# A change to a kernel

A Trainium2 kernel in raw Bass. Each change is traced through the code before it is run; then its result is given, and at the end why.

## The inputs

From the reference program:

~~~python
D_MODEL = 1024
BATCH = 1
SEQ = 1024
DEPTH = 1
DEC_BATCH = 1
DEC_SEQ = 64
PAST_LEN = 2048
CHUNK = 64
Q_BLOCK = 128
MIX_WIDTH = D_MODEL
DIFF_WIDTH = MIX_WIDTH // 2
SB_WIDTH = MIX_WIDTH - DIFF_WIDTH
DIFF_HEADS = 4
DIFF_QK_DIM = 64
DIFF_V_DIM = DIFF_WIDTH // DIFF_HEADS
DIFF_QK_WIDTH = DIFF_HEADS * 2 * DIFF_QK_DIM
SB_HEADS = 8
SB_HEAD_DIM = SB_WIDTH // SB_HEADS
IN_WIDTH = 2 * DIFF_QK_WIDTH + DIFF_WIDTH + 3 * SB_WIDTH
D_FF = -(-8 * D_MODEL // (3 * 256)) * 256
RMS_EPS = 1e-6
NEG_INF = -1e30
kernel_name = 'hymba_diff_stickbreak_stream_step'
_drawn_inputs = setup_inputs
def setup_inputs(seed: int = 0) -> dict:
    key = jax.random.key(seed)
    ks = jax.random.split(key, 20)
    f32 = jnp.float32
    nrm = lambda k, shape, scale: jax.random.normal(k, shape, f32) * scale
    return {
        'x_prompt': nrm(ks[0], (BATCH, SEQ, D_MODEL), 1.0),
        'x_sample': nrm(ks[1], (DEC_BATCH, DEC_SEQ, D_MODEL), 1.0),
        'cache_diff_k': nrm(ks[2], (DEPTH, DEC_BATCH, PAST_LEN, DIFF_HEADS, 2 * DIFF_QK_DIM), 1.0),
        'cache_diff_v': nrm(ks[3], (DEPTH, DEC_BATCH, PAST_LEN, DIFF_HEADS, DIFF_V_DIM), 1.0),
        'cache_sb_k': nrm(ks[4], (DEPTH, DEC_BATCH, PAST_LEN, SB_HEADS, SB_HEAD_DIM), 1.0),
        'cache_sb_v': nrm(ks[5], (DEPTH, DEC_BATCH, PAST_LEN, SB_HEADS, SB_HEAD_DIM), 1.0),
        'norm_attn_g': 1.0 + nrm(ks[6], (DEPTH, D_MODEL), 0.02),
        'w_in': nrm(ks[7], (DEPTH, D_MODEL, IN_WIDTH), D_MODEL ** -0.5),
        'lambda_q1': nrm(ks[8], (DEPTH, DIFF_QK_DIM), 0.1),
        'lambda_k1': nrm(ks[9], (DEPTH, DIFF_QK_DIM), 0.1),
        'lambda_q2': nrm(ks[10], (DEPTH, DIFF_QK_DIM), 0.1),
        'lambda_k2': nrm(ks[11], (DEPTH, DIFF_QK_DIM), 0.1),
        'diff_subln_g': 1.0 + nrm(ks[12], (DEPTH, DIFF_V_DIM), 0.02),
        'w_out': nrm(ks[13], (DEPTH, MIX_WIDTH, D_MODEL), MIX_WIDTH ** -0.5),
        'norm_ffn_g': 1.0 + nrm(ks[14], (DEPTH, D_MODEL), 0.02),
        'w_gate': nrm(ks[15], (DEPTH, D_MODEL, D_FF), D_MODEL ** -0.5),
        'w_up': nrm(ks[16], (DEPTH, D_MODEL, D_FF), D_MODEL ** -0.5),
        'w_down': nrm(ks[17], (DEPTH, D_FF, D_MODEL), D_FF ** -0.5),
        'norm_final_g': 1.0 + nrm(ks[18], (D_MODEL,), 0.02),
    }
def setup_inputs(seed=0):
    import zlib
    import numpy as np
    out = dict(_drawn_inputs(seed))
    spreads = {}
    factors = {'norm_attn_g': 2.734,
     'lambda_k1': 8.0,
     'lambda_q2': 8.0,
     'diff_subln_g': 6.046,
     'norm_ffn_g': 4.566,
     'norm_final_g': 8.402,
     'cache_diff_k': 8.0,
     'cache_diff_v': 8.0}
    for name, (base, spread) in spreads.items():
        noise = np.random.default_rng([zlib.crc32(name.encode()), seed]).standard_normal(out[name].shape)
        drawn = base * np.exp(spread * noise) if base else spread * noise
        out[name] = __import__('jax').numpy.asarray(drawn.astype(out[name].dtype))
    for name, factor in factors.items():
        out[name] = (out[name] * factor).astype(out[name].dtype)
    return out
~~~

## The kernel

This version passes the check below. Parts that the changes do not touch are left out, as marked.

~~~python
import itertools
import math
from contextlib import ExitStack
import concourse.bass as bass
from concourse import mybir
F32 = mybir.dt.float32
F32R = mybir.dt.float32r
ALU = mybir.AluOpType
ACT = mybir.ActivationFunctionType
AX = mybir.AxisListType
P = 128
CHUNK = 64
EPS = 1e-6
# ... lines 14 to 19 stand in the diff
    n = seq // P
    return [i for r in range(n // 2) for i in (r, n // 2 + r)] + [n]
# ... lines 22 to 24 left out
def norm_rows_act(nc, act, src, junk, sumsq, done, count):
    if count:
        act.wait_ge(done, count)
    nc.scalar.activation(junk, src, ACT.Square, accum_out=sumsq).then_inc(done, 1)
# ... lines 29 to 32 left out
def project(nc, t):
    dec, seq = t["dec"], t["seq"]
    tiles = token_tiles(seq, dec)
    NT = len(tiles)
    D = t["x_prompt"].shape[1]
    KD = D // P
    HK = KD // 2
    HT = seq // 2
    TT = HT // P
    order = list(range(TT)) + [NT - 1] + list(range(TT, NT - 1))
    rows = [tiles[i] for i in order]
    SAMPLE = TT
    NPROD = 7
    NG = t["w_in"].shape[1] // (2 * BANK)
    M = NPROD * NG
# ... lines 48 to 51 left out
    for _ in range(NG - 1):
        b11, b21, b12, b22, t2 = PLACES[-1]
        PLACES.append((b11, t2, b12, b21, b22))
    n_parts = [[("n", p, j) for j in range(2)] for p in range(TT + 1)]
    later = [(side, n) for n in range(4, M) for side in "ab"]
# ... lines 57 to 65 stand in the diff
    copy_order = [("p1", 0, r) for r in range(TT)]
    copy_order += [x for g in range(NG) for x in
                   ([("p1", g, r) for r in range(TT)] if g else []) + [("sample", 2 * g)] +
                   [("p5", g, r) for r in range(TT)] + [("sample", 2 * g + 1)]]
    high, low, sum_of, copy_of = ({what: n + 1 for n, what in enumerate(order_of)}
                                  for order_of in (high_order, low_order, sum_order, copy_order))
    with ExitStack() as ctx:
        def sbuf(name, shape, dtype=F32):
            return ctx.enter_context(nc.sbuf_tensor(name, shape, dtype))
        def psum(name, shape):
            return ctx.enter_context(nc.psum_tensor(name, shape, F32))
        def sem(name):
            return ctx.enter_context(nc.semaphore(name))
        a_raw = sbuf("a_raw", [P, 7, HK, HT])
# ... lines 80 to 86 left out
        s_out = t["s_out"]
# ... lines 88 to 95 left out
        ps_s = psum("ps_s", [P, 3, BANK])
# ... lines 97 to 99 left out
        g_loaded = sem("g_loaded")
# ... lines 101 to 103 left out
        turned = sem("turned")
        n_raw = sem("n_raw")
        highs_done = sem("highs_done")
        lows_done = sem("lows_done")
# ... lines 108 to 111 left out
        summed = sem("summed")
        steps_cleared = sem("steps_cleared")
        steps_loaded, steps_stored = t["steps_loaded"], t["steps_stored"]
        steps_made = sem("steps_made")
        stored = t["stored"]
# ... lines 117 to 122 stand in the diff
        def factors(n):
            g, q = divmod(n, NPROD)
            b11, b21, b12, b22, t2 = (w_raw[:, s] for s in PLACES[g])
            return ((a11, b11), (a12, b21), (s1, b11), (s2, t2), (s3, b12), (a22, b21), (s4, b22))[q]
        def landed(g, b):
# ... lines 128 to 137 left out
        def adds(n, r, last=True):
# ... lines 139 to 141 left out
        def wait_product(eng, n):
            eng.wait_ge(projected, done(n, TT - 1))
# ... lines 144 to 151 left out
        def _(sp):
# ... lines 153 to 175 left out
            for p in range(NT):
                if p:
                    load_x(p)
                if p == 0:
                    sp.dma_start(g_sb, t["norm_attn_g"].partition_broadcast(P)).then_inc(g_loaded, 16)
                for part in ((0,), (1, 2, 3))[p] if p < 2 else ():
                    k = slice(2 * (part % 2), 2 * (part % 2) + 2)
                    c = t["groups"][0] * BANK
                    sp.dma_start(w_raw[:, part // 2, k], w_in[:, 2 * part:2 * part + 2, c:c + BANK]) \
                        .then_inc(w_first_loaded[part], 16)
# ... lines 186 to 220 stand in the diff
                    load_w(g + 1, 1)
                    load_w(g + 1, 2)
                    load_w(g + 1, 3)
                if g == 0:
# ... lines 225 to 233 stand in the diff
        @block.gpsimd
        def _(pool):
            for p in range(NT):
                n = rows[p][1]
# ... lines 238 to 262 left out
        def _(act):
# ... lines 264 to 297 left out
            def store(g, upper, r):
                act.wait_ge(added, adds(NPROD * g + (5 if upper else 6), r))
                if g == TURNED:
                    dst = t["queries_T"][1 - upper][r * P:(r + 1) * P, upper * HT:(upper + 1) * HT]
                else:
                    dst = t["proj_out"][2 * g + 1 - upper][0][upper * HT + r * P:upper * HT + (r + 1) * P, :]
                act.dma_start(dst, out_sb[:, r]).then_inc(stored[r], 16)
# ... lines 305 to 309 left out
            def high_a(n, cols=slice(None)):
                wait_product(act, n - 2)
                nc.scalar.copy(slot(n)[0][:, :, cols], factors(n)[0][:, :, cols]).then_inc(highs_done, 1)
            def high_b(n):
# ... lines 314 to 317 left out
                else:
                    act.wait_ge(*landed(g, {0: 0, 1: 1, 6: 3}[q]))
                nc.scalar.copy(slot(n)[2], factors(n)[1]).then_inc(highs_done, 1)
# ... lines 321 to 326 stand in the diff
            turned_out(0)
            square(1)
# ... lines 329 to 360 left out
            for n in range(2, M):
                g, q = divmod(n, NPROD)
                for r in range(TT):
                    if q == 0:
                        copy_1(g, r)
# ... lines 366 to 372 stand in the diff
                if n + 2 < M:
                    if n + 2 in (4, 6):
# ... lines 375 to 381 left out
        def _(dve):
# ... lines 383 to 391 left out
            def low_n(p):
                t0, n = rows[p]
                for j in range(2):
                    dve.wait_ge(highs_done, high["n", p, j])
                    if p == SAMPLE:
                        hi, lo = (s_parts[:, j * HK:(j + 1) * HK, a:a + n] for a in (0, n))
                    else:
                        hi, lo = (x[:, :, t0:t0 + n] for x in slot(j)[0:2])
# ... lines 400 to 459 left out
            def add(n, r):
# ... lines 461 to 474 left out
                elif q == 4:
                    dve.wait_ge(added, adds(n - 1, r))
                    if g:
                        dve.wait_ge(stored[r], 32 * g)
# ... lines 479 to 484 left out
                else:
# ... lines 486 to 491 stand in the diff
            norm(0)
# ... lines 493 to 496 left out
            for k in (2, 3):
                nc.vector.tensor_copy(slot(0)[2][:, k], w_raw[:, 0, k]).then_inc(lows_done, 1)
            for k in (2, 3):
                dve.wait_ge(lows_done, low["own", k])
                _, _, hi, lo = slot(0)
# ... lines 502 to 543 left out
            low_sum(3, 3)
            sum_3()
# ... lines 546 to 554 stand in the diff
                    low_a(n + 2, ("a", n + 2))
                    low_b(n + 2)
# ... lines 557 to 563 left out
                if n == 8:
                    dve.wait_ge(g_loaded, 80)
                    for j in range(2):
                        nc.vector.tensor_tensor_reduce(lam_prod[:, j], lambdas[:, 2 * j], lambdas[:, 2 * j + 1], 1.0, 0.0,
                                                       ALU.mult, ALU.add, t["lam"][:, j:j + 1]).then_inc(t["lam_dve"], 1)
        @block.tensor
        def _(pe):
            def turn(p, j):
                n = rows[p][1]
                pe.wait_ge(normed, p + 1)
                if p:
                    pe.wait_ge(n_raw, 2 * (p - 1) + j + 1)
                out = ps_s[:, j].rearrange("p (k n) -> p k n", n=P)
# ... lines 577 to 582 stand in the diff
                cols = slice(r * P, (r + 1) * P)
                if n // NPROD == TURNED:
# ... lines 585 to 640 left out
            for n in range(2, M):
                g, q = divmod(n, NPROD)
                for r in range(TT):
                    if r == TT - 1 and q in (0, 1, 4, 6):
                        multiply_sample(n)
                    if n in (2, 3):
                        pe.wait_ge(lows_done, low[("s1", "s2")[n - 2], r])
                    if r == 0:
                        pe.wait_ge(lows_done, low["b", n])
                    res = free_bank(n, r)
                    for k in range(HK):
                        if n == 2 and r == 0 and k == 2:
                            turn(8, 0)
# ... lines 654 to 659 stand in the diff
    landed = t["m_loaded"][i % 2]
    sp.dma_start(t["md"][0:n, i % 2], t["mixed"][t0:t0 + n, 0:half]).then_inc(landed, 16)
    sp.dma_start(t["ms_raw"][:, i % 2, :, 0:n],
                 t["mixedT"].rearrange("(k p) n -> p k n", p=P)[:, :, t0:t0 + n]).then_inc(landed, 16)
    if t0 == t["seq"]:
        sp.dma_start(t["m1"], t["mixed1"][t0:t0 + n, :]).then_inc(landed, 16)
def norm_heads_dve(nc, dve, t, i):
    NT = t["seq"] // P + 1
# ... lines 668 to 695 left out
    NT = t["seq"] // P + 1
# ... lines 697 to 701 left out
def attend(nc, t):
    seq, dec, past = t["seq"], t["dec"], t["past"]
    NU, ND, SPU = 8, 4, 5
    NSTEP, SB0 = NU * SPU, ND * SPU
    LIVE = past + dec
    KW = seq + LIVE
    NB = seq // P
# ... lines 709 to 716 stand in the diff
    RAW, RING, ZS, AT, LAG, POS = 6, 4, 4, 4, 2, 5
    SCORE, EXP, JOIN = 3, 2, 1
    PP = 4 * P
# ... lines 720 to 726 stand in the diff
        return SPU - 1 if is_diff(x) else 2
    def is_sample(x):
        return x % SPU == sample_place(x)
    def is_diff(x):
        return x < SB0
    def parts(x):
# ... lines 733 to 736 left out
    def segments(n):
        ends = list(range(BANK, n, BANK)) + [n]
# ... lines 739 to 749 left out
    def groups(x):
        sizes = (4, 4, 3, 3, 3) if is_sample(x) else (3, 3, 3) if is_diff(x) else (4, 4, 4, 4, 2)
        ends = list(itertools.accumulate(sizes))
# ... lines 753 to 763 left out
    pieces = [("q", "new", 0, 0), ("k", "new", 0, 0), ("q", "new", PP, PP), ("k", "new", PP, PP),
              ("qk", "sample", 0, seq + past)]
    pieces += [("k", "cache", r, seq + r) for r in range(0, past, PP)]
    assert len(pieces) == PREPS
# ... lines 768 to 774 stand in the diff
    vpieces = [("new", r, PP, r // P) for r in range(0, seq, PP)]
    vpieces += [("cache", r, PP, NB + r // P) for r in range(0, past, PP)] + [("sample", 0, dec, VT - 1)]
    assert len(vpieces) == VPIECES
# ... lines 778 to 787 left out
        for s, slots in enumerate(SLICES):
# ... lines 789 to 796 left out
        for kind, table in (("prep", prep_at), ("shift", shift_at), ("wout", wout_at)):
# ... lines 798 to 803 left out
    def q_scale(u):
        return QSCALE / SLOPES[u] if u < ND else QSCALE
    def source(u, kind, where):
        side = "d" if u < ND else "s"
        return t[f"{where}_{side}{kind}"][:, (u % ND) * P:(u % ND + 1) * P]
# ... lines 809 to 817 stand in the diff
        if kind == "prep":
            return 2 if pieces[piece[1]][0] == "qk" else 1
# ... lines 820 to 824 left out
    for e, (kind, piece) in enumerate(raw_list):
        raw_landed.append((raw_landed[e - RAW] if e >= RAW else 0) + 16 * raw_loads(kind, piece))
    t["raw_final"] = {slot_of(e): raw_landed[e] for e in range(len(raw_list))}
    with ExitStack() as ctx:
        def sbuf(name, shape, dtype=F32):
            return ctx.enter_context(nc.sbuf_tensor(name, shape, dtype))
        def psum(name, shape):
# ... lines 832 to 849 stand in the diff
        lam = t["lam"]
        z_arena = sbuf("z", [P, ZS, SLOT])
# ... lines 852 to 864 left out
        raw_loaded = t["raw_loaded"]
# ... lines 866 to 872 left out
        zeroed = sem("zeroed")
        tables = sem("tables")
        near_done = sem("near_done")
        lowest_scaled = sem("lowest_scaled")
# ... lines 877 to 881 left out
        prep_lo = sem("prep_lo")
        scored = sem("scored")
        biased = sem("biased")
# ... lines 885 to 901 left out
        def _(sp):
            def load_raw(e):
# ... lines 904 to 920 left out
                slot, landed = raw[:, slot_of(e)], raw_loaded[slot_of(e)]
# ... lines 922 to 924 left out
                elif kind == "prep":
                    u, j = piece
                    what, where, r, _ = pieces[j]
# ... lines 928 to 930 left out
                    elif what == "q":
                        src = t["queries_T"][u // ND][u % ND * P:(u % ND + 1) * P, r:r + PP]
                        sp.dma_start(slot.rearrange("p a b -> p (a b)"), src).then_inc(landed, 16)
                    else:
                        src = source(u, what, where)[r:r + PP, :].rearrange("(i p) n -> p i n", p=P)
                        sp.dma_start(slot, src).then_inc(landed, 16)
                else:
                    u, j = piece
                    where, r, rows, _ = vpieces[j]
                    src = source(u, "v", where)
                    if where == "sample":
# ... lines 942 to 948 stand in the diff
                            .then_inc(landed, 16)
                    else:
                        sp.dma_start(slot, src[r - 1:r + PP - 1, :].rearrange("(i p) n -> p i n", p=P)) \
                            .then_inc(landed, 16)
            def load_values(u):
                if u >= 2:
                    sp.wait_ge(a_used, grp0[SPU * (u - 1)])
                for j, (where, r, rows, place) in enumerate(vpieces):
                    landed = v_near[u % 2] if j < 2 else v_far[u % 2]
                    src = source(u, "v", where)[r:r + rows, :]
                    if u >= ND and where == "cache":
                        src = t["cache_steps"][r:r + rows, (u - ND) * P:(u - ND + 1) * P]
                    if rows >= P:
                        sp.dma_start(v[u % 2][:, place:place + rows // P],
                                     src.rearrange("(i p) n -> p i n", p=P)).then_inc(landed, 16)
                    else:
                        sp.dma_start(v[u % 2][0:rows, place], src).then_inc(landed, 16)
                if u >= ND:
                    if u >= ND + 2:
                        sp.wait_ge(o_done, SPU * (u - 1))
                    last = source(u, "v", "new").rearrange("(b p) n -> p n b", p=P)[P - 1]
                    sp.dma_start(v_last[u % 2][:, 0:NB], last, allow_slow_non_contiguous=True).then_inc(v_last_loaded[u % 2], 16)
                    sp.dma_start(v_last[u % 2][:, NB:NB + 1],
                                 source(u, "v", "sample")[dec - 1:dec, :].rearrange("r n -> n r"),
                                 allow_slow_non_contiguous=True) \
                        .then_inc(v_last_loaded[u % 2], 16)
            def store(x, only=None):
                u = x // SPU
                col = u * P
                sp.wait_ge(o_done, x + 1)
                o, landed = o_sb[:, x % 4], o_stored[x % 4]
                for r, (b, _, _) in enumerate(parts(x)):
                    if only is not None and r != only:
                        continue
                    tok = b * P
                    if is_sample(x) and is_diff(x):
                        sp.dma_start(t["mixed"][tok:tok + dec, col:col + P], o[0:dec, 0:P]).then_inc(landed, 16)
                        sp.dma_start(t["mixed1"][tok:tok + dec, col:col + P], o[dec:P, 0:P]).then_inc(landed, 16)
                    elif is_sample(x):
                        row = (u - ND) * P
                        for a in HALVES:
                            sp.dma_start(t["mixedT"][row + a:row + a + CHUNK, tok:tok + dec],
                                         o[a:a + CHUNK, 0:dec]).then_inc(landed, 16)
                    elif is_diff(x):
                        sp.dma_start(t["mixed"][tok:tok + P, col:col + P], o[:, r * P:(r + 1) * P]) \
                            .then_inc(landed, 16)
                    else:
                        row = (u - ND) * P
                        sp.dma_start(t["mixedT"][row:row + P, tok:tok + P], o[:, r * P:(r + 1) * P]) \
                            .then_inc(landed, 16)
            for slot in range(7):
                sp.wait_ge(t["stored"][slot], t["stored_qk"][slot])
# ... lines 1001 to 1003 left out
            for i in iterations:
# ... lines 1005 to 1011 stand in the diff
                if i == NSTEP - 3:
# ... lines 1013 to 1028 left out
        def _(pool):
            nc.gpsimd.memset(lowest[:], 0.0).then_inc(tables, 1)
            nc.gpsimd.iota(near[:], [[-1, seq]], base=seq - P, channel_multiplier=1,
                           allow_small_or_imprecise_dtypes=True).then_inc(tables, 1)
            for k, a in enumerate(HALVES):
# ... lines 1034 to 1039 stand in the diff
                nc.gpsimd.tensor_scalar(lowest[:, x % 4], lowest[:, x % 4], SLOPES[x // SPU], 0.0, ALU.mult,
                                        ALU.add).then_inc(lowest_scaled, 1)
# ... lines 1042 to 1058 left out
                scale_lowest(x)
            make_masks()
# ... lines 1061 to 1067 stand in the diff
                if u >= 2 and j == 0:
                    act.wait_ge(scored, seg0[SPU * (u - 1)])
                if what == "q":
                    e = raw_of["prep", piece]
                    act.wait_ge(raw_loaded[slot_of(e)], raw_landed[e])
                    src = raw[:, slot_of(e)].rearrange("p a b -> p (a b)")
                else:
                    act.wait_ge(prep_turned, turned_count(piece))
                    src = ps_z[:, bank_of["prep", piece] % RING]
                if what == "k":
                    nc.scalar.copy(kT_hi[u % 2][:, place:place + PP], src).then_inc(prep_hi, 1)
                elif what == "q":
                    nc.scalar.activation(qT_hi[u % 2][:, place:place + PP], src, ACT.Copy,
                                         scale=q_scale(u)).then_inc(prep_hi, 1)
# ... lines 1082 to 1086 left out
            def exps(x, j):
# ... lines 1088 to 1090 left out
                if is_sample(x):
                    r, h, n, at, low = 0, 0, LIVE, 0, len(units(x)) - 1
                else:
                    r, h = divmod(j, 2)
                    _, off, n = parts(x)[r]
# ... lines 1096 to 1175 left out
        def _(dve):
            def prepare(piece):
                u, j = piece
                what, _, _, place = pieces[j]
                dve.wait_ge(prep_hi, prep_count(piece))
                if what == "q":
                    src = raw[:, slot_of(raw_of["prep", piece])].rearrange("p a b -> p (a b)")
                else:
                    src = ps_z[:, bank_of["prep", piece] % RING]
                if what == "k":
                    nc.vector.tensor_tensor(kT_lo[u % 2][:, place:place + PP], src,
# ... lines 1187 to 1195 stand in the diff
                        nc.vector.scalar_tensor_tensor(qS_lo[u % 2][part], src[a:a + CHUNK, 0:dec], q_scale(u),
                                                       qS_hi[u % 2][part].bitcast(F32), ALU.mult, ALU.subtract)
                    nc.vector.tensor_tensor(kT_lo[u % 2][:, place:place + dec], src[:, P:P + dec],
                                            kT_hi[u % 2][:, place:place + dec].bitcast(F32),
                                            ALU.subtract).then_inc(prep_lo, 1)
# ... lines 1201 to 1210 left out
            def read_scores(x, j):
                r, a, m, c = units(x)[j]
                b, off, n = parts(x)[r]
# ... lines 1214 to 1294 left out
                nc.vector.tensor_copy(t["wo_hi"][k][:, j * BANK:(j + 1) * BANK],
                                      raw[:, slot_of(e)].rearrange("p a b -> p (a b)")).then_inc(wo_hi_done, 1)
            def low_w_out(n):
# ... lines 1298 to 1300 left out
                nc.vector.tensor_tensor(t["wo_lo"][k][part], raw[:, slot_of(raw_of["wout", n])].rearrange("p a b -> p (a b)"),
                                        t["wo_hi"][k][part].bitcast(F32), ALU.subtract).then_inc(wo_lo_done, 1)
            def negative_lambda():
# ... lines 1304 to 1306 left out
                nc.vector.tensor_scalar(lam[:, 5:6], lam[:, 4:5], -LAM_INIT, None, ALU.add).then_inc(lam_dve, 1)
                dve.wait_ge(lam_dve, 4)
# ... lines 1309 to 1320 stand in the diff
                    dve.wait_ge(lam_dve, 5)
                if i == 0:
# ... lines 1323 to 1344 left out
        def _(pe):
            def release(e):
                if e < RING:
                    return
                kind, what = bank_list[e - RING]
# ... lines 1350 to 1358 left out
            def prepare(piece):
                u, j = piece
                what = pieces[j][0]
# ... lines 1362 to 1369 left out
                for k in range(n):
                    last = nc.tensor.transpose(ps[:, k * P:k * P + m], raw[0:m, slot_of(e), k], t["ident"][0:m, 0:m])
                last.then_inc(prep_turned, 1)
            def score(x, j):
                u = x // SPU
# ... lines 1375 to 1384 stand in the diff
                if is_sample(x):
                    release(e)
                    out = ps_z[:, e % RING, 0:m]
                    k_hi, k_lo = kT_hi[u % 2][:, seq + a:seq + a + m], kT_lo[u % 2][:, seq + a:seq + a + m]
                    nc.tensor.matmul(out, qS_hi[u % 2], k_hi, start=True, stop=False)
                    nc.tensor.matmul(out, qS_hi[u % 2], k_lo, start=False, stop=False)
                    nc.tensor.matmul(out, qS_lo[u % 2], k_hi, start=False, stop=True).then_inc(scored, 1)
                    return
                release(e)
# ... lines 1394 to 1400 stand in the diff
                for h in range(2):
                    nc.tensor.matmul(outs[h], q_hi[h], k_lo[h], start=False, stop=False)
                for h in range(2):
                    nc.tensor.matmul(outs[h], q_lo[h], k_hi[h], start=False, stop=True).then_inc(scored, 1)
# ... lines 1405 to 1418 left out
                    last = nc.tensor.transpose(ps_aT[0:m, G % 2, k], z(x, at, m), t["ident"][:, :])
# ... lines 1420 to 1477 left out
    tiles = [token_tiles(t["seq"], t["dec"])[i] for i in mix_order(t["seq"])]
    NT = len(tiles)
    D = t["x_prompt"].shape[1]
    KD = D // P
    HK = KD // 2
    wo_hi, wo_lo = t["wo_hi"], t["wo_lo"]
    lam = t["lam"]
    with ExitStack() as ctx:
        def sbuf(name, shape, dtype=F32):
            return ctx.enter_context(nc.sbuf_tensor(name, shape, dtype))
# ... lines 1488 to 1510 left out
        g_loaded = sem("g_loaded3")
        combined = t["combined"]
        turned = sem("turned3")
# ... lines 1514 to 1527 left out
        ends = [(k + 1) * P - (TH - t["seq"] // 2) for k in range(NT // 2)]
# ... lines 1529 to 1717 left out
                        last = nc.tensor.transpose(ps_n[:, j, k, 0:n], xn[0:n, c:c + P], t["ident"][0:n, 0:n])
# ... lines 1719 to 1759 left out
    HK = x.shape[1] // 2
    return x[:, 0:HK, 0:P], x[:, HK:, 0:P], x[:, 0:HK, P:], x[:, HK:, P:]
def w_sum_dve(nc, dve, t, k):
    a11, _, a21, a22 = first_blocks(t)
# ... lines 1764 to 1780 left out
    HK, CW = w_hi.shape[1], t["half"] // 2
# ... lines 1782 to 1791 left out
    seq, dec = t["seq"], t["dec"]
    tiles = token_tiles(seq, dec)
    NT, T = len(tiles), seq + dec
    D = t["x_prompt"].shape[1]
    KD = D // P
    HK = KD // 2
# ... lines 1798 to 1802 left out
    NU = NF
    NPROD = 7
    M = NPROD * NU
# ... lines 1806 to 1809 left out
    TT = HT // P
    GROUPS = [range(k, min(k + 4, NP)) for k in range(0, NP, 4)]
    NG = len(GROUPS)
# ... lines 1813 to 1828 left out
        def sbuf(name, shape, dtype=F32):
            return ctx.enter_context(nc.sbuf_tensor(name, shape, dtype))
# ... lines 1831 to 1834 left out
        staging, shared, blocks, raw_n, spare = t["staging"], t["shared"], t["blocks"], t["raw_n"], t["spare"]
# ... lines 1836 to 1915 left out
        raw_loaded = t["raw_loaded"][0:RAWS]
# ... lines 1917 to 1932 left out
        g_loaded = sem("g_loaded4")
# ... lines 1934 to 2449 left out
def encoder_step(nc, t):
    D = t["x_prompt"].shape[1]
    tiles = token_tiles(t["seq"], t["dec"])
    T = t["seq"] + t["dec"]
    with (
        nc.sbuf_tensor("ident", [P, P], F32) as ident,
        nc.sbuf_tensor("neg_half", [P, 4], F32) as neg_half,
        nc.sbuf_tensor("lam", [P, 8], F32) as lam,
        nc.semaphore("lam_dve") as lam_dve,
        nc.sbuf_tensor("staging", [P, 3 * D], F32) as staging,
        nc.sbuf_tensor("shared", [P, 2 * D * D // P], F32R) as shared,
        nc.semaphore("m_loaded0") as m_loaded0,
        nc.semaphore("m_loaded1") as m_loaded1,
        nc.semaphore("pair_loaded0") as pair_loaded0,
        nc.semaphore("pair_loaded1") as pair_loaded1,
        nc.semaphore("parts_split_hi") as n_hi,
        nc.semaphore("parts_split_lo") as n_lo,
        nc.semaphore("part_sums") as sums,
        nc.sbuf_tensor("subln", [P, P], F32) as subln,
        nc.sbuf_tensor("head_stats", [P, 3, 2, t["mixed1"].shape[1] // P], F32) as head_stats,
        ExitStack() as ctx,
    ):
        stored = [ctx.enter_context(nc.semaphore(f"stored{i}")) for i in range(7)]
        raw_loaded = [ctx.enter_context(nc.semaphore(f"raw_loaded{i}")) for i in range(6)]
        o_stored = [ctx.enter_context(nc.semaphore(f"o_stored{i}")) for i in range(4)]
        t.update(lam_dve=lam_dve)
        t.update(ident=ident, neg_half=neg_half, lam=lam, staging=staging, shared=shared)
# ... lines 2477 to 2501 left out
        t["stored_all"] = [96] * 4 + [48] * 2 + [96]
        t["groups"] = [1, 2, 0, 3, 4, 5]
        t["proj_out"] = [t["proj_out"][i] for i in t["groups"]]
        t["cache_steps"] = nc.dram_tensor("cache_steps", (t["past"], half), F32, kind="Internal").ap()
# ... lines 2506 to 2514 stand in the diff
            @block.sync
            def _(sp):
                sp.dma_start(staging[:, 0:D], t["x_prompt"][0:P, :]).then_inc(t["x_first_loaded"], 16)
            @block.gpsimd
            def _(pool):
                nc.gpsimd.memset(ident[:], 0.0).then_inc(cleared, 1)
                nc.gpsimd.memset(neg_half[:], -0.5).then_inc(cleared, 1)
                pool.wait_ge(cleared, 2)
# ... lines 2523 to 2530 stand in the diff
        WIDTH = HK * TH
        with (
            nc.sbuf_tensor("blocks", [P, 5 * WIDTH], F32) as blocks,
            nc.sbuf_tensor("parts_early", [P, 6 * WIDTH], F32R) as parts_early,
            nc.psum_tensor("ps_feed", [P, 4, 2, BANK], F32) as ps,
        ):
# ... lines 2537 to 2550 left out
            at = 6 * WIDTH + 2 * HK * P
# ... lines 2552 to 2566 left out
    seq, dec, past, D = xp.shape[1], xs.shape[1], ck.shape[2], xp.shape[2]
# ... lines 2568 to 2581 left out
        rows = seq if "prompt" in name else dec
        shape = out_shapes.get(name, (rows, half))
# ... lines 2584 to 2591 left out
        for kind in "kv":
# ... lines 2593 to 2609 left out
~~~

## The check

Each version is built for the chip and then run in the instruction-level simulator with its race detector on. The run must end, and the outputs must be finite and agree with the reference within bounds. A version can fail by a data race, a semaphore race, a deadlock, NaN or inf, wrong values, a read of memory that it has not written, or a refusal by the build. The simulator fills memory that was never written with NaN and refuses most reads of bytes that still belong to an earlier tile. The race detector takes semaphore waits and drains, with what follows from them, as order. Queue order serves between TensorE's matmuls and transposes, except in the row-tile case below; on another engine it does not order a compute instruction's write after an earlier compute instruction's read, whatever the distance. It also counts as data races, when nothing orders them, two engines on one PSUM bank and 32-partition quadrant, reads included; two matmuls from different row tiles of one tiling mode into one bank and quadrant; and two Pool instructions in which different Q7 cores both read or both write the same 16 partitions, the cores being counted from each operand's start partition. A wait on an engine's compute instruction covers its earlier compute instructions. Most reads of SBUF or PSUM bytes last written under another tensor's name are refused, padding included.

## Change 1, to the kernel above

~~~diff
--- before.py
+++ after.py
@@ -14,6 +14,8 @@
 NEG_INF = -1e30
 LAM_INIT = 0.8 - 0.6 * math.exp(-0.3 * 0)
 BANK = 512
+QSCALE = -(64 ** -0.5)
+SLOPES = [2.0 ** (-8.0 / 4 * (u + 1)) for u in range(4)]
 def token_tiles(seq, dec):
     return [(i * P, P) for i in range(seq // P)] + [(seq, dec)]
 def mix_order(seq):
@@ -57,9 +59,10 @@
     first_parts = [("s1", 0), ("b", 2)] + [("s1", r) for r in range(1, TT)]
     first_parts += [("s2", 0), ("b", 3)] + [("s2", r) for r in range(1, TT)]
     high_order = [("w", 0), ("w", 1)] + n_parts[0] + [("w", k) for k in range(HK, KD)]
-    high_order += sum(n_parts[1:], []) + ["both"] + first_parts + later
+    first_unit = [("q", 0), ("q", 1), ("k", 0), ("k", 1)]
+    high_order += sum(n_parts[1:], []) + ["both"] + first_parts + later + first_unit
     low_order = [("w", 0), ("w", 1)] + n_parts[0] + [("own", 2), ("own", 3)] + [("w", k) for k in range(2, KD)]
-    low_order += sum(n_parts[1:], []) + ["both"] + first_parts + later
+    low_order += sum(n_parts[1:], []) + ["both"] + first_parts + later + first_unit
     sum_order = ["both", ("t1", 0), ("s1", 0), ("s1", 1), ("s1", 2), ("t2", 0), ("s1", 3)]
     sum_order += [("s2", r) for r in range(TT)] + ["s3", ("t3", 0), ("t4", 0), "s4"]
     sum_order += [(kind, g) for g in range(1, NG) for kind in ("t1", "t2", "t3", "t4")]
@@ -117,6 +120,14 @@
         early = s_raw[:].rearrange("p a k n -> p (a k n)")[:, 0:6 * CHUNK].rearrange("p (j n) -> p j n", n=CHUNK)
         lambdas, lam_prod = early[:, 0:4], early[:, 4:6]
         block = ctx.enter_context(nc.Block())
+        def first_raw(what):
+            kind, j = what
+            return a_raw[:, 2 * j + (kind == "k"), 0]
+        def first_half(parts, what):
+            kind, j = what
+            x = t["even_" + kind][parts]
+            return x[:, j * BANK:min((j + 1) * BANK, x.shape[1])]
+        first_scale = QSCALE / SLOPES[0]
         def slot(n):
             x = t["shared"][:, n % 2 * 4 * HK * BANK:(n % 2 + 1) * 4 * HK * BANK]
             return [x[:, j * HK * BANK:(j + 1) * HK * BANK].rearrange("p (k n) -> p k n", k=HK) for j in range(4)]
@@ -186,35 +197,33 @@
                 if p == 4:
                     load_w(0, 2)
                     load_w(0, 3)
-            def load_first_qk():
-                for s in range(7):
-                    sp.wait_ge(stored[s], t["stored_qk"][s])
-                sp.wait_ge(steps_stored, 16 * (t["cache_sv"].shape[0] // P))
-                q_place, k_place = t["raw_order"][0:2]
-                sp.dma_start(t["staging"][:, q_place * BANK:(q_place + 1) * BANK],
-                             t["queries_T"][0][0:P, 0:4 * P]).then_inc(t["raw_loaded"][q_place], 16)
-                sp.dma_start(t["staging"][:, k_place * BANK:(k_place + 1) * BANK].rearrange("p (i n) -> p i n", n=P),
-                             t["new_dk"][0:4 * P, 0:P].rearrange("(i p) n -> p i n", p=P)) \
-                    .then_inc(t["raw_loaded"][k_place], 16)
-            def load_more_qk():
-                places = t["raw_order"][2:5]
-                slots = [t["staging"][:, s * BANK:(s + 1) * BANK] for s in places]
-                landed = [t["raw_loaded"][s] for s in places]
-                sp.wait_ge(stored[places[0]], t["stored_all"][places[0]])
-                sp.dma_start(slots[0], t["queries_T"][0][0:P, 4 * P:8 * P]).then_inc(landed[0], 16)
-                sp.wait_ge(stored[places[1]], t["stored_all"][places[1]])
-                sp.dma_start(slots[1].rearrange("p (i n) -> p i n", n=P),
-                             t["new_dk"][4 * P:8 * P, 0:P].rearrange("(i p) n -> p i n", p=P)).then_inc(landed[1], 16)
-                sp.wait_ge(stored[places[2]], t["stored_all"][places[2]])
-                for j, kind in enumerate("qk"):
-                    sp.dma_start(slots[2][0:dec, j * P:(j + 1) * P],
-                                 t[f"sample_d{kind}"][:, 0:P]).then_inc(landed[2], 16)
+            def load_first_unit():
+                sp.wait_ge(lows_done, low["a", M - 1])
+                for j in range(2):
+                    rows_of = slice(j * BANK, (j + 1) * BANK)
+                    sp.dma_start(first_raw(("q", j)), t["queries_T"][0][0:P, rows_of]).then_inc(g_loaded, 16)
+                    sp.dma_start(first_raw(("k", j)).rearrange("p (i n) -> p i n", n=P),
+                                 t["new_dk"][rows_of, 0:P].rearrange("(i p) n -> p i n", p=P)).then_inc(g_loaded, 16)
+            def load_sample_and_cache(e):
+                place = t["raw_order"][e]
+                x, landed = t["staging"][:, place * BANK:(place + 1) * BANK], t["raw_loaded"][place]
+                if e == 0:
+                    for j, kind in enumerate("qk"):
+                        sp.dma_start(x[0:dec, j * P:(j + 1) * P], t[f"sample_d{kind}"][:, 0:P]).then_inc(landed, 16)
+                else:
+                    r = (e - 1) * BANK
+                    sp.dma_start(x.rearrange("p (i n) -> p i n", n=P),
+                                 t["cache_dk"][r:r + BANK, 0:P].rearrange("(i p) n -> p i n", p=P)).then_inc(landed, 16)
             for g in range(NG):
                 more = g + 1 < NG
-                if not more:
-                    load_first_qk()
                 if more:
                     load_w(g + 1, 0)
+                else:
+                    for place in range(7):
+                        sp.wait_ge(stored[place], t["stored_qk"][place])
+                    sp.wait_ge(steps_stored, 16 * (t["cache_sv"].shape[0] // P))
+                    for e in range(2):
+                        load_sample_and_cache(e)
                 store_half(c11, NPROD * g + 1, 0, 0, 4)
                 store_sample(2 * g)
                 if more:
@@ -225,9 +234,13 @@
                     sp.wait_ge(lows_done, low["both"])
                     for j, name in enumerate(("lambda_q1", "lambda_k1", "lambda_q2", "lambda_k2")):
                         sp.dma_start(lambdas[:, j], t[name].partition_broadcast(P)).then_inc(g_loaded, 16)
+                if not more:
+                    load_first_unit()
                 store_half(c12, NPROD * g + 4, 1, 1, 5)
                 if not more:
-                    load_more_qk()
+                    for e in range(2, 5):
+                        sp.wait_ge(stored[t["raw_order"][e]], t["stored_all"][t["raw_order"][e]])
+                        load_sample_and_cache(e)
                 store_sample(2 * g + 1)
             for s in (4, 5):
                 sp.wait_ge(stored[s], t["stored_all"][s])
@@ -321,6 +334,14 @@
             def high_sum(n, r):
                 act.wait_ge(sums_made, sum_of[("s1", "s2")[n - 2], r])
                 high_a(n, slice(r * P, (r + 1) * P))
+            def high_unit(what):
+                kind, j = what
+                if kind == "q":
+                    nc.scalar.activation(first_half(0, what), first_raw(what), ACT.Copy,
+                                         scale=first_scale).then_inc(highs_done, 1)
+                else:
+                    act.wait_ge(turned, 2 * NT + j + 1)
+                    nc.scalar.copy(first_half(0, what), ps_s[:, 2 * j]).then_inc(highs_done, 1)
             square(0)
             high_first(0)
             high_first(1)
@@ -366,7 +387,14 @@
                     if q == 2:
                         copy_5(g, r)
                 if n == M - 1:
-                    for r in range(TT - 1):
+                    nc.scalar.preload_act_table_set("natural_log_exp_and_others")
+                    act.wait_ge(g_loaded, 80 + 64)
+                    wait_product(act, M - 2)
+                    for what in first_unit[0:3]:
+                        high_unit(what)
+                    store(g, 0, 0)
+                    high_unit(first_unit[3])
+                    for r in range(1, TT - 1):
                         store(g, 0, r)
                 if n > 2 and q in (1, 6):
                     copy_sample(2 * g + q // 6)
@@ -486,6 +514,20 @@
                     dve.wait_ge(added, adds(NPROD * g + 3, r))
                     dve.wait_ge(stored[r], 32 * g + 16)
                     nc.vector.tensor_tensor(out_sb[:, r], ps, c22[:, r], ALU.add).then_inc(added, 1)
+            def low_unit(what):
+                kind, j = what
+                dve.wait_ge(highs_done, high[what])
+                hi, lo = first_half(0, what).bitcast(F32), first_half(1, what)
+                if kind == "q":
+                    x = first_raw(what)
+                    if j:
+                        nc.vector.scalar_tensor_tensor(t["even_last"][:], x[:, BANK - P:], first_scale,
+                                                       hi[:, BANK - P:], ALU.mult, ALU.subtract)
+                        x, hi = x[:, 0:BANK - P], hi[:, 0:BANK - P]
+                    nc.vector.scalar_tensor_tensor(lo, x, first_scale, hi, ALU.mult,
+                                                   ALU.subtract).then_inc(lows_done, 1)
+                else:
+                    nc.vector.tensor_tensor(lo, ps_s[:, 2 * j], hi, ALU.subtract).then_inc(lows_done, 1)
             def add_low_rows(m):
                 dve.wait_ge(copied, copy_of["sample", m])
                 nc.vector.tensor_tensor(s_out[:], sample_bank(m)[dec:2 * dec], s_out[:], ALU.add).then_inc(summed, 1)
@@ -546,9 +588,14 @@
             sum_t(0, 3)
             for n in range(2, M):
                 g, q = divmod(n, NPROD)
+                if n == M - 1:
+                    low_unit(first_unit[0])
+                    low_unit(first_unit[1])
                 if q not in (0, 2):
                     for r in range(TT):
                         add(n, r)
+                        if n == M - 1 and r < 2:
+                            low_unit(first_unit[2 + r])
                 if n > 2 and q in (1, 6):
                     add_low_rows(2 * g + q // 6)
                 if n + 2 < M:
@@ -577,6 +624,14 @@
                 for k in range(HK):
                     c = (HK * j + k) * P
                     last = nc.tensor.transpose(out[:, k, 0:n], xn[0:n, p % 2, c:c + P], t["ident"][0:n, 0:n])
+                last.then_inc(turned, 1)
+            def turn_unit(j):
+                pe.wait_ge(g_loaded, 80 + 64)
+                if j:
+                    pe.wait_ge(summed, 2 * (NG - 1) + 1)
+                for k in range(HK):
+                    last = nc.tensor.transpose(ps_s[:, 2 * j, k * P:(k + 1) * P],
+                                               first_raw(("k", j))[:, k * P:(k + 1) * P], t["ident"][:, :])
                 last.then_inc(turned, 1)
             def passes(n, r, k, res, start):
                 a_hi, a_lo, b_hi, b_lo = slot(n)
@@ -654,6 +709,8 @@
                             turn(8, 1)
                         last = passes(n, r, k, res, k == 0)
                     last.then_inc(projected, 1)
+                    if n == M - 1 and r < 2:
+                        turn_unit(r)
 def load_mixed(t, sp, i):
     t0, n = token_tiles(t["seq"], t["dec"])[mix_order(t["seq"])[i]]
     half = t["mixed1"].shape[1]
@@ -709,8 +766,6 @@
     HALF = (NB + 1) * P
     SLOT = 2 * HALF
     VT = NB + -(-LIVE // P)
-    QSCALE = -(64 ** -0.5)
-    SLOPES = [2.0 ** (-8.0 / ND * (u + 1)) for u in range(ND)]
     MASKED = 1e30
     WIDE = 256
     READY = 5
@@ -720,7 +775,7 @@
     PREPS, VPIECES = 9, 7
     SHIFTED = (0, 1, VPIECES - 1)
     EARLY = t["w_out"].shape[0] // P
-    FIRST = -6
+    FIRST, MADE = -3, 4
     HALVES = (0, CHUNK)
     SLICES = ((0, 1), (2, 3), (4,))
     def sample_place(x):
@@ -768,7 +823,9 @@
     prep_at, shift_at, wout_at = {}, {}, {}
     for u in range(NU):
         for j in range(PREPS):
-            prep_at.setdefault(SPU * u - 6 + j // 2, []).append((u, j))
+            if u or j >= MADE:
+                at = FIRST + (j - MADE) // 2 if not u else -1 + (j + 1) // 2 if u == 1 else SPU * u - 6 + j // 2
+                prep_at.setdefault(at, []).append((u, j))
         if u >= ND:
             for j, i in zip(SHIFTED, (-2, -1, 0)):
                 shift_at.setdefault(SPU * u + i, []).append((u, j))
@@ -809,9 +866,9 @@
     def slot_of(e):
         return t["raw_order"][e % RAW]
     def prep_count(piece):
-        return PREPS * piece[0] + piece[1] + 1
+        return PREPS * piece[0] + piece[1] + 1 - MADE
     def turned_count(piece):
-        return (PREPS - 2) * piece[0] + sum(what != "q" for what, _, _, _ in pieces[:piece[1] + 1])
+        return (PREPS - 2) * piece[0] + sum(what != "q" for what, _, _, _ in pieces[:piece[1] + 1]) - MADE // 2
     def shift_count(piece):
         return len(SHIFTED) * (piece[0] - ND) + SHIFTED.index(piece[1]) + 1
     def raw_loads(kind, piece):
@@ -832,18 +889,10 @@
             return ctx.enter_context(nc.psum_tensor(name, shape, F32))
         def sem(name):
             return ctx.enter_context(nc.semaphore(name))
-        taken = [0]
-        def share(n):
-            a = taken[0]
-            taken[0] += n
-            return t["shared"][:, a:a + n]
-        kT_hi = [share(KW), sbuf("kT_hi", [P, KW], F32R)[:]]
-        kT_lo = [share(KW), sbuf("kT_lo", [P, KW], F32R)[:]]
-        qT_hi = [share(seq), sbuf("qT_hi", [P, seq], F32R)[:]]
-        qT_lo = [sbuf(f"qT_lo{b}", [P, seq], F32R)[:] for b in range(2)]
+        kT_hi, kT_lo = ([t["even_k"][a], sbuf(name, [P, KW], F32R)[:]] for a, name in enumerate(("kT_hi", "kT_lo")))
+        qT_hi, qT_lo = ([t["even_q"][a], sbuf(name, [P, seq], F32R)[:]] for a, name in enumerate(("qT_hi", "qT_lo")))
         qS_hi = [sbuf(f"qS_hi{b}", [P, P], F32R)[:] for b in range(2)]
         qS_lo = [sbuf(f"qS_lo{b}", [P, P], F32R)[:] for b in range(2)]
-        assert taken[0] <= t["wo_early"]
         v = [sbuf(f"v{b}", [P, VT, P])[:] for b in range(2)]
         v_last = [sbuf(f"v_last{b}", [P, NB + 1])[:] for b in range(2)]
         raw = t["staging"][:].rearrange("p (s i n) -> p s i n", s=RAW, n=P)
@@ -942,7 +991,7 @@
                         sp.dma_start(slot[0:1, 0], source(u, "v", "cache")[past - 1:past, :]).then_inc(landed, 16)
                         sp.dma_start(slot[1:dec, 0], src[0:dec - 1, :]).then_inc(landed, 16)
                     elif r == 0:
-                        sp.wait_ge(zeroed, 1)
+                        sp.wait_ge(zeroed, 10)
                         sp.dma_start(slot[0:1, 0], zero_row[0:1, :]).then_inc(landed, 16)
                         sp.dma_start(slot[1:P, 0], src[0:P - 1, :]).then_inc(landed, 16)
                         sp.dma_start(slot[:, 1:4], src[P - 1:PP - 1, :].rearrange("(i p) n -> p i n", p=P)) \
@@ -1005,7 +1054,9 @@
                 while loaded < len(raw_list) and loaded <= raw_last[i] + RAW - 1:
                     load_raw(loaded)
                     loaded += 1
-                if i % SPU == 1 and 0 <= (i + 4) // SPU < NU:
+                if i == FIRST:
+                    load_values(0)
+                if i % SPU == 1 and 0 < i and (i + 4) // SPU < NU:
                     load_values((i + 4) // SPU)
                 if 0 <= i - 2:
                     store(i - 2)
@@ -1034,6 +1085,11 @@
                 pool.wait_ge(tables, k + 2)
                 nc.gpsimd.iota(far[a:a + CHUNK], [[-1, LIVE]], base=past, channel_multiplier=1,
                                allow_small_or_imprecise_dtypes=True).then_inc(tables, 1)
+            for q in qS_hi + qS_lo:
+                for a in HALVES:
+                    off = q[a:a + CHUNK, CHUNK - a:P - a].bitcast(mybir.dt.uint32)
+                    nc.gpsimd.memset(off, 0).then_inc(zeroed, 1)
+            pool.wait_ge(zeroed, 10)
             def scale_lowest(x):
                 pool.wait_ge(tables, 4)
                 pool.wait_ge(biased, seg0[x + 1])
@@ -1061,7 +1117,6 @@
             norm_heads_pool(nc, pool, t, 0)
         @block.scalar
         def _(act):
-            nc.scalar.preload_act_table_set("natural_log_exp_and_others")
             def prepare(piece):
                 u, j = piece
                 what, _, _, place = pieces[j]
@@ -1187,9 +1242,13 @@
                                             kT_hi[u % 2][:, place:place + PP].bitcast(F32),
                                             ALU.subtract).then_inc(prep_lo, 1)
                 elif what == "q":
-                    nc.vector.scalar_tensor_tensor(qT_lo[u % 2][:, place:place + PP], src, q_scale(u),
-                                                   qT_hi[u % 2][:, place:place + PP].bitcast(F32), ALU.mult,
-                                                   ALU.subtract).then_inc(prep_lo, 1)
+                    hi, lo = qT_hi[u % 2][:, place:place + PP].bitcast(F32), qT_lo[u % 2]
+                    lo = lo[:, place:min(place + PP, lo.shape[1])]
+                    if u % 2 == 0 and place:
+                        nc.vector.scalar_tensor_tensor(t["even_last"][:], src[:, PP - P:], q_scale(u), hi[:, PP - P:],
+                                                       ALU.mult, ALU.subtract)
+                        src, hi = src[:, 0:PP - P], hi[:, 0:PP - P]
+                    nc.vector.scalar_tensor_tensor(lo, src, q_scale(u), hi, ALU.mult, ALU.subtract).then_inc(prep_lo, 1)
                 else:
                     for a in HALVES:
                         part = (slice(a, a + CHUNK), slice(a, a + CHUNK))
@@ -1309,12 +1368,8 @@
                 nc.vector.tensor_copy(lam_rows[CHUNK:], lam[CHUNK:, 5:6]).then_inc(lam_dve, 1)
             nc.vector.memset(zero_row[:], 0.0).then_inc(zeroed, 1)
             nc.vector.memset(lam_rows[0:CHUNK], 1.0).then_inc(zeroed, 1)
-            for q in qS_hi + qS_lo:
-                for a in HALVES:
-                    off = q[a:a + CHUNK, CHUNK - a:P - a].bitcast(mybir.dt.uint32)
-                    nc.vector.memset(off, 0).then_inc(zeroed, 1)
             for i in iterations:
-                if i == FIRST + 1:
+                if i == FIRST:
                     near_distances()
                 if i == -1:
                     negative_lambda()
@@ -1375,10 +1430,10 @@
                 r, a, m, c = units(x)[j]
                 b = parts(x)[r][0]
                 e = bank_of["score", (x, j)]
-                if j == 0 and x % SPU == 0:
-                    pe.wait_ge(prep_lo, PREPS * u + 4)
+                if j == 0 and x % SPU == 0 and u:
+                    pe.wait_ge(prep_lo, prep_count((u, 3)))
                 if j == 0 and is_sample(x):
-                    pe.wait_ge(prep_lo, PREPS * (u + 1))
+                    pe.wait_ge(prep_lo, prep_count((u, PREPS - 1)))
                     if u < 2:
                         pe.wait_ge(zeroed, 10)
                 m = max(m, WIDE)
@@ -1394,7 +1449,9 @@
                 release(e + 1)
                 rows = [slice(h, h + CHUNK) for h in HALVES]
                 outs = [ps_z[:, (e + h) % RING, 0:m] for h in range(2)]
-                q_hi, q_lo = ([q[u % 2][p, b * P:(b + 1) * P] for p in rows] for q in (qT_hi, qT_lo))
+                q_hi = [qT_hi[u % 2][p, b * P:(b + 1) * P] for p in rows]
+                q_lo = [t["even_last"][p] if u % 2 == 0 and b == NB - 1 else qT_lo[u % 2][p, b * P:(b + 1) * P]
+                        for p in rows]
                 k_hi, k_lo = ([k[u % 2][p, a:a + m] for p in rows] for k in (kT_hi, kT_lo))
                 for h in range(2):
                     nc.tensor.matmul(outs[h], q_hi[h], k_hi[h], start=True, stop=False)
@@ -2506,9 +2563,14 @@
         t["queries_T"] = [nc.dram_tensor(f"queries_T{i}", (half, t["seq"]), F32, kind="Internal").ap()
                           for i in range(2)]
         t["raw_order"] = [4, 5, 0, 1, 2, 3]
-        t["wo_early"] = D * D // P
-        t["wo_hi"], t["wo_lo"] = ([shared[:, a + (k % (D // P // 2)) * D + (t["wo_early"] if k < D // P // 2 else 0):][:, 0:D]
+        upper = D * D // P
+        t["wo_hi"], t["wo_lo"] = ([shared[:, a + (k % (D // P // 2)) * D + (0 if k < D // P // 2 else upper):][:, 0:D]
                                    for k in range(D // P)] for a in (0, D * D // P // 2))
+        KW = t["seq"] + t["past"] + t["dec"]
+        ends = list(itertools.accumulate((upper, KW, KW, t["seq"], t["seq"] - P)))
+        assert ends[-1] <= shared.shape[1]
+        t["even_k"] = [shared[:, a:a + KW] for a in ends[0:2]]
+        t["even_q"] = [shared[:, a:b] for a, b in zip(ends[2:4], ends[3:5])]
         cleared = ctx.enter_context(nc.semaphore("cleared"))
         t["x_first_loaded"] = ctx.enter_context(nc.semaphore("x_first_loaded"))
         with nc.Block() as block:
@@ -2523,8 +2585,9 @@
                 nc.gpsimd.affine_select(out=ident[:], in_=ident[:], compare_op=ALU.not_equal, fill=1.0, base=0,
                                         pattern=[[-1, P]], channel_multiplier=1).then_inc(cleared, 1)
                 pool.wait_ge(cleared, 3)
-        with nc.sbuf_tensor("s_out", [t["dec"], BANK], F32) as s_out:
-            t["s_out"] = s_out
+        with nc.sbuf_tensor("s_out", [t["dec"], BANK], F32) as s_out, \
+                nc.sbuf_tensor("even_last", [P, P], F32R) as even_last:
+            t["s_out"], t["even_last"] = s_out, even_last
             project(nc, t)
             attend(nc, t)
         TH, HK = T // 2, D // P // 2
~~~

### Trace

1. The diff in order.
 - `QSCALE` and `SLOPES` become module constants.
 - project: `first_unit` is appended to `high_order` and `low_order`. `first_raw` is in `a_raw` and `first_half` in `shared`.
 - SP: `load_first_unit` adds 64 to `g_loaded`. `load_sample_and_cache` fills staging places 4, 5, 0, 1, 2.
 - ACT gets `high_unit` and the table preload, DVE `low_unit` and `even_last`, PE `turn_unit` into `ps_s` banks 0 and 2.
 - attend: `FIRST, MADE = -3, 4`, new `prep_at`, shifted counts, `load_values(0)` at `FIRST`, qS memsets moved to Pool with `zeroed` waits of 10, `even_last` in `prepare` and `score`.
 - encoder_step: the `wo` halves swap, `even_k` and `even_q` are carved from `shared`, and `even_last` is a new [128,128] tensor.

2. Shapes. `shared` has 2·1024·1024/128 = 16384 columns and `upper` is 8192. KW = 1024+2048+64 = 3136. `ends` = 8192, 11328, 14464, 15488, 16384, so the assert holds with equality. `even_q[1]` has 896 columns, and the last 128 live in `even_last`. In `first_half(1, ("q", 1))` the slice is 512:896, 384 wide, which matches `x[:, 0:BANK - P]`. For `hi`, 512:1024 splits as 384 + 128. All agree.

3. Does the new write into `shared[8192:]` hit a slot still read? IN_WIDTH is 3072, NG = 3, M = 21. A slot takes 4·4·512 = 8192 columns, so n = 19 owns the upper half and n = 20 the lower. ACT does `wait_product(act, M - 2)` before the first `high_unit`. A wait on PE covers its earlier instructions, so all reads of slot 1 are over. DVE enters only through `high[what]`, behind that wait. Closed by `wait_product(act, M - 2)`.

4. Are `a_raw` blocks 0 to 3 still wanted when SP overwrites them? SP waits `lows_done, low["a", M - 1]`, that is, the low of a for n = 20, issued on DVE in trip 18. Behind it stands the high of a for n = 20 on ACT, the last a-side read there, and all earlier ones. The b side reads `w_raw`. Sums made from a were consumed by those highs. Closed.

5. Is the DRAM source complete? `queries_T` comes from group `TURNED`, `new_dk` from a stored group. SP waits `stored[place], t["stored_qk"][place]` for all seven places in the `else` branch of the same g, earlier on SP than `load_first_unit`; the removed `load_first_qk` had the same waits at the same trip. The waits survived the removal.

6. `g_loaded`: 16 for `g_sb`, 4·16 for the lambdas, 80 in all; four more DMAs give 144. Can DVE's wait for 80 at n = 8 be met by the new ones? They are issued only after a low that DVE makes in trip 18, later than its trip 8. No. The waits at 144 are for the full total. Closed.

7. `turned`: 2·9 = 18 earlier turns, then 19 and 20. `act.wait_ge(turned, 2 * NT + j + 1)` matches. Each k block is [p, i·128+n]; a transpose per i gives feature by token, as kT wants. The transposes take fp32 input and write fp32 PSUM.

8. `ps_s` banks. `turn_unit(0)` takes bank 0 and `turn_unit(1)` bank 2, the latter after `summed` 5, that is, sample sums 0 to 4. `sample_bank` is left out, so which bank sum 5 accumulates in is not visible; `turn` used banks 0 and 1, and skipping bank 1 now fits sum 5 being there. ACT reads a bank before `highs_done`, DVE after it, so these two do not meet in it. DVE's low of k takes one PSUM input, as the Trainium skill's PSUM page requires. No printed line gives a conflict.

9. Deadlock at n = 20? The issue orders are:
 - PE: product r0, `turn_unit(0)`, r1, `turn_unit(1)`, r2, r3.
 - ACT: q0, q1, k0, store r0, k1, stores r1, r2.
 - DVE: low q0, low q1, add r0, low k0, add r1, low k1, adds r2, r3.

 Store r0 needs add r0, which needs product r0 and the lows of q, which need highs already issued. High k1 needs `turn_unit(1)`, which needs product r1 and `summed` 5 (made in trip 15). Low k1 needs only high k1. SP reaches `load_first_unit` after the stores of products 15 and sample 4, all earlier work. SP's later waits on `stored` 0 to 2 need ACT's stores, which do not need SP after `load_first_unit`. No cycle. Highs and lows run in the order q0, q1, k0, k1, matching `first_unit`.

10. The write to `even_last` carries no increment. The next DVE instruction increments `lows_done` or `prep_lo`, and a wait on it covers the earlier one. For u = 0, is there any wait in `score` now, given `and u`? The wait on `prep_lo` at `x % SPU == 0` is skipped for u = 0, the sample's waits stay; the highs and lows belong to project's block, which ends before attend's block starts. For u = 2, ACT waits `scored, seg0[SPU * (u - 1)]` at j = 0, and DVE follows through `prep_hi`, so PE's reads of `even_last` for u = 0 are over. Closed.

11. Counts in attend. u = 0 preps j = 4..8: `prep_count` gives 1..5; (1, 0) gives 6. `turned_count((0, 4))` = 3−2 = 1, (0, 8) is 5, (1, 1) is 7+1−2 = 6. `score` for u = 1 waits 9, which is j = 3; the sample of u = 0 waits 5. Timing: (0, 8) at i = −1; u = 1 goes j 0 at −1, 1–2 at 0, 3–4 at 1, 5–6 at 2, 7–8 at 3, still in order.

12. Raw entries 0..4 are now (0,4)..(0,8). Entry 0 is the qk sample with two loads (32), then cache rows 0, 512, 1024, 1536 with 16 each. `load_sample_and_cache` gives exactly these, in places 4, 5, 0, 1, 2. Five entries were preloaded before and five are now, so a skip count of five still fits; its line is left out.

13. Pool memsets. Values: 2 on DVE + 8 on Pool = 10, and `sp.wait_ge(zeroed, 1)` was raised to 10, so no partial wait on mixed incrementers is printed. Cores: the 64-partition operands start at 0 or 64. Memsets from 64 are repeated with the same start, and near and `lowest`, at start 0, are covered by `pool.wait_ge(tables, k + 2)`. Later Pool work is behind `pool.wait_ge(zeroed, 10)`. DVE's two memsets precede its loop, so that wait cannot lock. Closed.

14. `load_values(0)` moves from i = −4, which no longer exists, to −3; i = 1 still gives unit 1. `near_distances` at `FIRST` is at the top of the DVE loop.

15. `wo`: the eight early pieces are k < 4, now at columns 0..8191, which attend's unit buffers no longer use. k ≥ 4 takes the upper half, over `even_k`. The loader and later users of `shared` are left out. `even_last` costs 512 bytes in project, where the total is not printed.

16. Forecast. No fault was found. The riskiest access is the write of unit 0's parts over slot 1, closed by `wait_product(act, M - 2)`; remaining doubt lies in `sample_bank` and left-out users of the `wo` halves. The version is expected to pass.

Verdict before the run: it passes the check (chance of passing: 80 in 100).

### Result

The version passed the check. It also gave the right result on a Trainium2 chip.

## Why change 1 passed

A near version failed with a data race:

~~~text
RaceCondition: Serialization hazard (Pool instruction with Q7 core 0 writing SBUF partitions 64-79 then Pool instruction with Q7 core 4 writing SBUF partitions 64-79): the earlier instruction is Pool instruction #104 and engine Pool is only synchronized with Pool instructions through #96 when the current instruction issues; two Q7 cores both reading, or both writing, the same 16 SBUF partitions at the same time can corrupt data and hang the Pool engine (seen on trn2 hardware). Make the Pool engine wait for the earlier instruction's completion before it issues the current one.
Earlier instruction:
[cut]
~~~

From that version to this one:

~~~diff
--- before.py
+++ after.py
@@ -1090,4 +1090,5 @@
                     off = q[a:a + CHUNK, CHUNK - a:P - a].bitcast(mybir.dt.uint32)
                     nc.gpsimd.memset(off, 0).then_inc(zeroed, 1)
+            pool.wait_ge(zeroed, 10)
             def scale_lowest(x):
                 pool.wait_ge(tables, 4)
~~~

The easiest place to break is the move of the eight qS memsets from DVE to Pool. Each writes 64 partitions, `q[a:a + CHUNK, ...]` with `a` 0 or 64. The cores are counted from the operand's start partition, so in a memset starting at 64 core 0 writes partitions 64-79, while in a Pool instruction starting at 0 core 4 writes them.

The memsets carry only `.then_inc(zeroed, 1)`, and the Pool work after them, such as `scale_lowest`, writes `lowest[:, x % 4]` from partition 0. Its waits on `tables` and `biased` do not name the memsets' semaphore.

The line that keeps it right is `pool.wait_ge(zeroed, 10)` after the loop: eight Pool memsets and two DVE memsets make 10, so passing it means every memset has completed.

The near version lacks just this line. Its message names core 0, then core 4, writing partitions 64-79, with Pool synchronized only through #96 while the earlier instruction is #104. That gap of eight fits the eight memsets, so #104 is likely the last one, starting at 64; the later instruction's text is cut, and a full-height Pool write after the loop is likely. The rule comes from the message; the Trainium skill's GPSIMD page also says that consecutive Pool instructions are no barrier between cores.

The trace in hindsight. Step 13 decided it: it counted cores from the start partition and named `pool.wait_ge(zeroed, 10)`, the line the near version lacks. Recounted: 2 + 8 = 10, and `#104` less `#96` is 8.

Step 11 holds in "u = 1 goes j 0 at −1, 1–2 at 0, 3–4 at 1": `-1 + (j + 1) // 2` gives j = 0 at −1, 1–2 at 0, 3–4 at 1, 5–6 at 2, 7–8 at 3, as it says. Its counts also recompute: 5, 6, 9, and turned 1, 5, 6.



Step 8 left `sample_bank` open, step 12 the skip count, step 15 the `wo` users; all rested on left-out lines. The pass settles them for the simulator, and the chip run gave right values.

To carry over. When memsets on partition halves move to Pool, check that Pool waits for their completion before a Pool instruction with another start partition writes the same partitions, and that the wait's count includes every incrementer.
